# A change to a kernel

A Trainium2 kernel in Tile for eight cores. Each change is traced through the code before it is run; then its result is given, and at the end why.

## The inputs

From the reference program:

~~~python
D_MODEL = 1024
BATCH = 1
SEQ = 2048
DEPTH = 1
HEAD_DIM = 64
D_DIFF = D_MODEL // 2
D_DIL = D_MODEL - D_DIFF
DIFF_V_DIM = 2 * HEAD_DIM
N_HEADS_DIFF = D_DIFF // DIFF_V_DIM
N_HEADS_DIL = D_DIL // HEAD_DIM
D_MIX = D_DIFF + D_DIL
D_IN = 3 * D_DIFF + 3 * D_DIL
DIL_PATTERNS = ((128, 1), (512, 4), (2048, 16))
DIL_BLOCK = 64
Q_BLOCK = 128
D_FF = 4 * D_MODEL
D_PLE = 256
ROPE_THETA = 10000.0
NORM_EPS = 1e-6
SUBLN_EPS = 1e-5
NEG_INF = -1e30
kernel_name = "hybrid_diffattn_dilated_encoder_layer"
_drawn_inputs = setup_float32
def setup_float32(seed: int = 0) -> dict:
    key = jax.random.key(0)
    ks = jax.random.split(key, 20)
    f32 = jnp.float32
    nrm = lambda k, shape, s: jax.random.normal(k, shape, f32) * s
    gain = lambda k, shape: 1.0 + 0.05 * jax.random.normal(k, shape, f32)
    return {
        "x": jax.random.normal(ks[0], (BATCH, SEQ, D_MODEL), f32),
        "p": jax.random.normal(ks[1], (DEPTH, BATCH, SEQ, D_PLE), f32),
        "w_in": nrm(ks[2], (DEPTH, D_MODEL, D_IN), D_MODEL ** -0.5),
        "w_out": nrm(ks[3], (DEPTH, D_MIX, D_MODEL), D_MIX ** -0.5),
        "g_mix": gain(ks[4], (DEPTH, D_MODEL)),
        "lambda_q1": nrm(ks[5], (DEPTH, HEAD_DIM), 0.1),
        "lambda_k1": nrm(ks[6], (DEPTH, HEAD_DIM), 0.1),
        "lambda_q2": nrm(ks[7], (DEPTH, HEAD_DIM), 0.1),
        "lambda_k2": nrm(ks[8], (DEPTH, HEAD_DIM), 0.1),
        "g_subln": gain(ks[9], (DEPTH, DIFF_V_DIM)),
        "g_mlp": gain(ks[10], (DEPTH, D_MODEL)),
        "w_up": nrm(ks[11], (DEPTH, D_MODEL, D_FF), D_MODEL ** -0.5),
        "w_down": nrm(ks[12], (DEPTH, D_FF, D_MODEL), 0.5 * D_FF ** -0.5),
        "g_ple": gain(ks[13], (DEPTH, D_MODEL)),
        "w_ple_gate": nrm(ks[14], (DEPTH, D_MODEL, D_MODEL), D_MODEL ** -0.5),
        "w_ple_proj": nrm(ks[15], (DEPTH, D_PLE, D_MODEL), D_PLE ** -0.5),
        "g_final": gain(ks[16], (D_MODEL,)),
    }
def setup_float32(seed=0):
    import zlib
    import numpy as np
    out = dict(_drawn_inputs(seed))
    spreads = {}
    factors = {'lambda_q1': 8.0, 'lambda_k2': 3.149, 'g_ple': 7.338}
    for name, (base, spread) in spreads.items():
        noise = np.random.default_rng([zlib.crc32(name.encode()), seed]).standard_normal(out[name].shape)
        drawn = base * np.exp(spread * noise) if base else spread * noise
        out[name] = __import__('jax').numpy.asarray(drawn.astype(out[name].dtype))
    for name, factor in factors.items():
        out[name] = (out[name] * factor).astype(out[name].dtype)
    return out
def setup_inputs():
    return {k: jnp.asarray(v).astype(jnp.bfloat16) for k, v in setup_float32(0).items()}
~~~

## The kernel

This version passes the check below. Parts that the changes do not touch are left out, as marked.

~~~python
import math
import numpy as np
import ml_dtypes
import concourse.bass as bass
import concourse.tile as tile
from concourse import mybir
from concourse.replica_groups import get_cc_xor_peer_info
BF = mybir.dt.bfloat16
F = mybir.dt.float32
ACT = mybir.ActivationFunctionType
ALU = mybir.AluOpType
AX = mybir.AxisListType
RG = [list(range(8))]
S = 2048
D = 1024
def input_shard_spec():
    return {
        "x": (None, ("core_a", "core_b", "hbm"), None),
        "p": (None, None, ("core_a", "core_b", "hbm"), None),
    }
def _tables():
    bf = ml_dtypes.bfloat16
# ... lines 23 to 26 left out
    sinT = np.concatenate([-sin, sin, -sin, sin], axis=0)
    big = np.float32(3.3e38)
    pp = np.arange(128)[:, None]
    c = np.arange(256)[None, :]
    m = np.where((c >= pp) & (c <= pp + 128), big, 0.0)
    ma = np.concatenate([m[:, 128:256], m[:, 0:128], m, m, m], axis=1)
    m16 = np.where(np.abs(pp - np.arange(128)[None, :]) <= 64, big, 0.0)
    misc = np.concatenate([np.eye(128), m16, ma], axis=1)
    dl = np.abs(np.arange(3968)[None, :] - 1920 - pp)
    hit = (dl <= 64) | ((dl <= 256) & (dl % 4 == 0)) | ((dl <= 1024) & (dl % 16 == 0))
    win = np.where(hit, big, -big)
    return (
        np.concatenate([cosT, sinT], axis=0).astype(np.float32).astype(bf),
        np.concatenate([np.zeros(256), np.ones(2048), np.zeros(256), np.ones(4096), np.zeros(2048)])[None, :].repeat(2, axis=0).astype(np.float32).astype(bf),
        misc.astype(np.float32).astype(bf),
        win.astype(np.float32).astype(bf),
    )
def kernel(tc, ins, outs):
# ... lines 45 to 48 left out
    trig = nc.inline_tensor(trig_np, name="trig")
    misc_d = nc.inline_tensor(misc_np, name="misc_tab")
    pid = nc.gpsimd.partition_id()
    pid_sp = nc.sync.partition_id()
    KB = 1024
    from contextlib import ExitStack
    with ExitStack() as st:
# ... lines 56 to 58 left out
        sm = st.enter_context(tc.sbuf_pool(name="sm", bufs=4))
        pb = st.enter_context(tc.psum_pool(name="pb", bufs=4))
        po = st.enter_context(tc.psum_pool(name="po", bufs=4))
        dr = st.enter_context(tc.tile_pool(name="dr", bufs=1, space=bass.MemoryType.DRAM))
        def after(inst, prev):
            tc.add_manual_dep(
                inst.ins, prev.ins.name,
                mybir.DependencyInfo(mybir.DependencyClass.NoSync, mybir.DependencyReason.DATA), reason="order")
        loads = []
        def wload(out, in_):
            i = nc.sync.dma_start(out=out, in_=in_)
            loads.append(i)
            if len(loads) > 2:
                tc.add_manual_dep(
                    i.ins, loads[-3].ins.name,
                    mybir.DependencyInfo(mybir.DependencyClass.Sync, mybir.DependencyReason.DATA),
                    reason="bounded prefetch",
                )
            return i
        xin = sb.tile([128, 2, D], BF, name="xin")
        for c in range(2):
            nc.sync.dma_start(out=xin[:, c, :], in_=ins["x"][0, 128 * c:128 * c + 128, :])
        misc = sb.tile([128, 1280], BF, name="misc")
        ident, m16, ma = misc[:, 0:128], misc[:, 128:256], misc[:, 256:1280]
        growa = ov.tile([8, 128], BF, name="growa", offset=121 * KB)
        grow = ov.tile([32, 128], BF, name="grow", offset=122 * KB)
        nc.vector.memset(grow[:], 0.0)
        nc.scalar.dma_start(out=growa[:], in_=ins["g_mix"][0, :].rearrange("(k p) -> k p", p=128))
        nc.scalar.dma_start(out=misc[:, 0:128], in_=misc_d[:, 0:128])
        cs = ov.tile([128, 2, 256], BF, name="cs", offset=123 * KB)
        nc.gpsimd.dma_start(out=cs[:], in_=trig[:, bass.ds(pid * 256, 256)].rearrange("(a p) t -> p a t", a=2))
        win = {}
        order = [("kd", 512), ("qd", 0), ("kg", 2048), ("qg", 1536), ("vg", 2560), ("vd", 1024)]
        for i, (n, c0) in enumerate(order):
            t = ov.tile([128, 8, 512], BF, name=f"win_{n}", offset=8 * KB * i)
            win[n] = t
            for a_, b_ in ((0, 256), (256, 512)) if i == 0 else ((0, 512),):
                wload(t[:, :, a_:b_], ins["w_in"][0, :, c0 + a_:c0 + b_].rearrange("(k p) n -> p k n", p=128))
        nc.sync.dma_start(out=grow[0:8, :], in_=ins["g_mlp"][0, :].rearrange("(k p) -> k p", p=128))
        nc.sync.dma_start(out=grow[8:16, :], in_=ins["g_ple"][0, :].rearrange("(k p) -> k p", p=128))
        nc.sync.dma_start(out=grow[16:17, :], in_=ins["g_subln"][0:1, :])
        nc.sync.dma_start(out=misc[:, 128:1280], in_=misc_d[:, 128:1280])
        lamv = ov.tile([128, 4, 64], BF, name="lamv", offset=117 * KB)
        for i, n in enumerate(["lambda_q1", "lambda_q2", "lambda_k1", "lambda_k2"]):
            nc.sync.dma_start(out=lamv[:, i, :], in_=ins[n][0, :].partition_broadcast(128))
        gfin = sb.tile([128, D], BF, name="gfin")
        nc.sync.dma_start(out=gfin[:], in_=ins["g_final"][:].partition_broadcast(128))
        prow = ov.tile([128, 2, 256], BF, name="prow", offset=116 * KB)
        nc.sync.dma_start(out=prow[:], in_=ins["p"][0, 0].rearrange("(c p) e -> p c e", c=2))
        RX, RO, R4 = 128 * KB, 136 * KB, 64 * KB
        o = RO
        def at(shape, name, dt=BF, **kw):
            nonlocal o
            t = ov.tile(shape, dt, name=name, offset=o, **kw)
            n = 2 if dt == BF else 4
            for d in shape[1:]:
                n *= d
            o += (n + 31) // 32 * 32 * kw.get("bufs", 1)
            return t
        sK = at([64, 8, 2, 256], "sK")
        sQ = at([64, 8, 2, 2, 64], "sQ")
# ... lines 120 to 141 left out
        zt = ov.tile([128, 2, 64], BF, name="zt", offset=120 * KB)
        nc.vector.memset(zt[:], 0.0)
        vpad = dr.tile([2560, 64], BF, name="vpad")
        nc.sync.dma_start(out=Kd[64:66, :], in_=rows[:, 0:2560])
        nc.sync.dma_start(out=rK[64:66].rearrange("p s m r -> p (s m r)"), in_=rows[:, 2560:6656])
        nc.sync.dma_start(out=rQ[64:66].rearrange("p s m c i -> p (s m c i)"), in_=rows[:, 6656:8704])
        nc.sync.dma_start(out=Qd[64:66, :], in_=rows[:, 6656:8704])
        nc.sync.dma_start(out=vpad[0:256, :].rearrange("(t p) d -> p t d", p=128), in_=zt[:])
        nc.sync.dma_start(out=vpad[2304:2560, :].rearrange("(t p) d -> p t d", p=128), in_=zt[:])
        w_ple = ov.tile([128, 2, D], BF, name="w_ple_s", offset=RX + 4 * KB)
        wload(w_ple[:], ins["w_ple_proj"][0].rearrange("(k p) n -> p k n", p=128))
        nc.vector.memset(sV[:, :, :, 128:130], 1.0)
        def late_consts(after):
            def ms(ap, v):
                i = nc.gpsimd.memset(ap, v)
                tc.add_manual_dep(
                    i.ins, after.ins.name,
                    mybir.DependencyInfo(mybir.DependencyClass.Sync, mybir.DependencyReason.DATA), reason="norm first")
            ms(Kd[0:64, 0:256], 0.0)
# ... lines 161 to 168 left out
        gcol = sb.tile([128, 32], F, name="gcol")
        gsub = sb.tile([128, 1], F, name="gsub")
        neglam = sb.tile([128, 1], F, name="neglam")
        def gains(src, lo, n):
            gps = po.tile([128, 32], BF, name="one")
            nc.tensor.transpose(gps[:, 0:n], src[0:n, :], ident[0:n, 0:n])
            nc.vector.tensor_copy(gcol[:, lo:lo + n], gps[:, 0:n])
        def late_gains():
            gains(grow, 8, 24)
            nc.vector.tensor_scalar(gsub[:], gcol[:, 24:25], 1.0 - (0.8 - 0.6), None, op0=ALU.mult)
            lamp = ov.tile([128, 2, 64], F, name="lamp", offset=118 * KB)
            nc.vector.tensor_tensor(lamp[:], lamv[:, 0:2, :], lamv[:, 2:4, :], op=ALU.mult)
            lams = sb.tile([128, 2], F, name="lams")
            nc.vector.tensor_reduce(lams[:], lamp[:], axis=AX.X, op=ALU.add)
            lame = sb.tile([128, 2], F, name="lame")
            nc.scalar.activation(lame[:], lams[:], ACT.Exp)
            lam_init = 0.8 - 0.6 * math.exp(0.0)
            nc.vector.scalar_tensor_tensor(neglam[:], lame[:, 1:2], -lam_init, lame[:, 0:1], op0=ALU.add, op1=ALU.subtract)
        warm = ov.tile([128, 512], BF, name="warm", offset=114 * KB + 512)
        nc.vector.memset(warm[:], 0.0)
        wps = po.tile([128, 512], F, name="one")
        for _ in range(6):
            nc.tensor.matmul(wps[:], warm[:, 0:128], warm[:], start=True, stop=True)
        gains(growa, 0, 8)
        mhalf = sb.tile([128, 4], F, name="mhalf")
        nc.vector.memset(mhalf[:], -0.5)
        def rsqrt(out, in_, eps, n):
            t = sm.tile([128, n], F, name=f"rs_in{n}")
            nc.gpsimd.tensor_scalar(t[:], in_, eps, None, op0=ALU.add)
            return nc.gpsimd.tensor_tensor(out, t[:], mhalf[:, 0:n], op=ALU.pow)
        xT = ov.tile([128, 8, 256], BF, name="xT", offset=RX)
        rx = sb.tile([128, 2], F, name="rx")
        ssx = sm.tile([128, 2], F, name="ssx")
        for c in range(2):
            junk = ov.tile([128, D], BF, name="junk_in", offset=124 * KB)
            sq_i = nc.scalar.activation(junk[:], xin[:, c, :], ACT.Square, scale=1.0 / math.sqrt(D), accum_out=ssx[:, c:c + 1])
        for n in range(2):
            for c in range(2):
                tp = po.tile([128, 4, 128], BF, name="one")
                for k in range(4):
                    nc.tensor.transpose(tp[:, k, :], xin[:, c, 128 * (4 * n + k):128 * (4 * n + k) + 128], ident)
                if n and c:
                    for k in range(4):
                        after(nc.scalar.activation(xT[:, 4 + k, 128:256], tp[:, k, :], ACT.Copy, scale=gcol[:, 4 + k:5 + k]), sq_i)
                    continue
                nc.vector.tensor_tensor(
                    xT[:, 4 * n:4 * n + 4, 128 * c:128 * c + 128], tp[:],
                    gcol[:, 4 * n:4 * n + 4].unsqueeze(2).broadcast_to([128, 4, 128]), op=ALU.mult)
        rx_i = rsqrt(rx[:], ssx[:], 1e-6, 2)
        rhi = sm.tile([128, 2], BF, name="rhi")
        nc.vector.tensor_copy(rhi[:], rx[:])
        rlo = sm.tile([128, 2], BF, name="rlo")
        nc.vector.tensor_tensor(rlo[:], rx[:], rhi[:], op=ALU.subtract)
        rbc = po.tile([128, 2, 128], F, name="one")
        for c in range(2):
            nc.tensor.matmul(rbc[:, c, :], rhi[:, c:c + 1].broadcast_to([128, 128]), ident, start=True, stop=False)
            rbc_mm = nc.tensor.matmul(rbc[:, c, :], rlo[:, c:c + 1].broadcast_to([128, 128]), ident, start=False, stop=True)
        cs2 = sb.tile([128, 2, 256], BF, name="cs2")
        for a in range(2):
            cs2_i = nc.vector.tensor_tensor(cs2[:, a, :], cs[:, a, :], rbc[:].rearrange("p c t -> p (c t)"), op=ALU.mult)
        ropen = [0]
        raws = []
        ones2 = sb.tile([128, 2], BF, name="ones2")
        nc.vector.memset(ones2[:], 0.0)
        nc.vector.memset(ones2[0:64, 0:1], 1.0)
        nc.vector.memset(ones2[64:128, 1:2], 1.0)
        sqs = []
        kd_mm = [None]
        def rope_block(wt):
            i = ropen[0] % 2
            ropen[0] += 1
            raw = ov.tile([128, 4, 256], BF, name=f"raw{ropen[0]}", offset=(48 + 8 * i) * KB)
            sw = ov.tile([128, 4, 256], BF, name=f"sw{ropen[0]}", offset=(50 + 8 * i) * KB)
            m1 = ov.tile([128, 4, 256], BF, name=f"m1{ropen[0]}", offset=(52 + 8 * i) * KB)
            m2 = ov.tile([128, 4, 256], BF, name=f"m2{ropen[0]}", offset=(54 + 8 * i) * KB)
            for hh in range(2):
                e = slice(2 * hh, 2 * hh + 2)
                ps = pb.tile([128, 2, 256], F, name="big")
                for b in range(2):
                    for k in range(8):
                        mm = nc.tensor.matmul(ps[:, b, :], wt[:, k, 128 * (2 * hh + b):128 * (2 * hh + b) + 128], xT[:, k, :], start=(k == 0), stop=(k == 7))
                        if len(raws) < 2 and (hh or b):
                            after(mm, rbc_mm)
                        elif len(raws) == 2:
                            after(mm, kd_mm[0])
                        kd_mm[0] = mm if len(raws) < 2 else kd_mm[0]
                raws.append(nc.scalar.copy(raw[:, e, :], ps[:]))
                sq = ov.tile([128, 2, 256], BF, name="sq", offset=126 * KB, bufs=2)
                nc.scalar.activation(sq[:], raw[:, e, :], ACT.Square)
                sqs.append(sq)
                for g in range(4):
                    i_ = nc.vector.tensor_copy(sw[32 * g:32 * g + 32, e, :], raw[32 * (g ^ 1):32 * (g ^ 1) + 32, e, :])
                    if len(raws) <= 2:
                        after(i_, cs2_i)
                nc.vector.tensor_tensor(m1[:, e, :], raw[:, e, :], cs2[:, 0, :].unsqueeze(1).broadcast_to([128, 2, 256]), op=ALU.mult)
                norm_cols(sq, len(sqs) - 1)
                nc.vector.tensor_tensor(m2[:, e, :], sw[:, e, :], cs2[:, 1, :].unsqueeze(1).broadcast_to([128, 2, 256]), op=ALU.mult)
            return m1, m2
        def a2a(dst, src, pattern):
            with tc.collective(replica_groups=RG, shared_outs=[dst], sems=1) as cc:
                (recv,) = cc.sems
                inc = cc.remote_dma_broadcast_einops(dst, src, remote_sem=recv, rearrange=pattern)
                cc.wait_inc(recv, inc, acquire=[dst])
        PAT = "R p S f -> S p R f"
# ... lines 273 to 279 left out
        def norm_cols(sq, i):
            for b in range(2):
                for c in range(2):
                    nc.tensor.matmul(nps[0][:, c, 2 * (2 * i + b):2 * (2 * i + b) + 2], sq[:, b, 128 * c:128 * c + 128], ones2[:],
                                     start=True, stop=True)
        def norm_flags():
            nm = sm.tile([128, 2], F, name="nm")
            nc.vector.tensor_reduce(nm[:], nps[0][:], axis=AX.X, op=ALU.max)
            nc.vector.tensor_tensor(nm[:], nm[:], rx[:], op=ALU.mult)
            nmb = sm.tile([128, 2], F, name="nmb")
            nc.vector.tensor_tensor(nmb[:], nm[:], rx[:], op=ALU.mult)
            nc.vector.tensor_copy(sVd[:, :, :, 64], nmb[:].unsqueeze(1).broadcast_to([128, 8, 2]))
            nc.vector.tensor_copy(sVd[:, :, :, 65], nmb[:].unsqueeze(1).broadcast_to([128, 8, 2]))
        def v_block(wt, evac):
            for c in range(2):
                ps = po.tile([128, 512], F, name="one")
                for k in range(8):
                    nc.tensor.matmul(ps[:], xT[:, k, 128 * c:128 * c + 128], wt[:, k, :], start=(k == 0), stop=(k == 7))
                evac(c, ps)
        with tc.collective(replica_groups=RG, shared_outs=[dK, dQ, dKg, dQg, dV, dVg], sems=6) as cc:
            incs = {}
            def send(i, dst, src):
                incs[i] = cc.remote_dma_broadcast_einops(dst, src, remote_sem=cc.sems[i], rearrange=PAT)
            def wait(i, dst):
                cc.wait_inc(cc.sems[i], incs[i], acquire=[dst])
            nps[0] = po.tile([128, 2, 32], F, name="one")
            m1, m2 = rope_block(win["kd"])
            sK5 = sK[:].rearrange("p (h u) m r -> p h u m r", u=2)
            for m in range(2):
                q = slice(64 * m, 64 * m + 64)
                nc.vector.tensor_tensor(sK5[:, :, 0, m, :], m1[q], m2[q], op=ALU.add)
            nc.vector.tensor_copy(sK5[:, :, 1, :, :], sK5[:, :, 0, :, :])
            send(0, dK, sK[:].rearrange("p s m r -> p s (m r)"))
            late_consts(rx_i)
            m1, m2 = rope_block(win["qd"])
            for m in range(2):
                q = slice(64 * m, 64 * m + 64)
                for c in range(2):
                    v1 = m1[q, :, 128 * c:128 * c + 128].rearrange("p h (u i) -> p h u i", u=2)
                    v2 = m2[q, :, 128 * c:128 * c + 128].rearrange("p h (u i) -> p h u i", u=2)
                    ov_ = sQ[:, :, m, c, :].rearrange("p (h u) i -> p h u i", u=2)
                    nc.vector.tensor_tensor(ov_, v1, v2, op=ALU.add)
            send(1, dQ, sQ[:].rearrange("p s m c i -> p s (m c i)"))
            for i, n, dst, rdst in ((2, "kg", sDk, dKg), (3, "qg", sDq, dQg)):
                m1, m2 = rope_block(win[n])
                d4 = dst[:].rearrange("p (b u) r -> p b u r", u=2)
                for u in range(2):
                    q = slice(64 * u, 64 * u + 64)
                    nc.vector.tensor_tensor(d4[:, :, u, :], m1[q], m2[q], op=ALU.add)
                send(i, rdst, dst[:])
            norm_flags()
            wait(0, dK)
            wait(1, dQ)
            v_block(win["vg"], lambda c, ps: nc.scalar.activation(
                sVd[:, :, c, 0:64], ps[:].rearrange("p (h d) -> p h d", h=8), ACT.Copy, scale=rx[:, c:c + 1]))
            send(5, dVg, sVd[:].rearrange("p s c d -> p s (c d)"))
            late_gains()
            pT = sb.tile([128, 2, 256], BF, name="pT")
            tp = po.tile([128, 2, 256], BF, name="one")
            for c in range(2):
                for k in range(2):
                    nc.tensor.transpose(tp[:, k, 128 * c:128 * c + 128], prow[:, c, 128 * k:128 * k + 128], ident)
            nc.vector.tensor_copy(pT[:], tp[:])
            def vd_evac(c, ps):
                o_ = sV[:, :, c, 0:128].rearrange("p (h u) d -> p h u d", u=2)
                i_ = ps[:].rearrange("p (h d) -> p h d", h=4).unsqueeze(2).broadcast_to([128, 4, 2, 128])
                nc.scalar.activation(o_, i_, ACT.Copy, scale=rx[:, c:c + 1])
            v_block(win["vd"], vd_evac)
            send(4, dV, sV[:].rearrange("p s c d -> p s (c d)"))
            wait(2, dKg)
# ... lines 350 to 357 left out
        def ple_proj(c, n):
            if n == 0:
                ple[c] = sb.tile([128, D], BF, name=f"ple{c}")
            ps = po.tile([128, 512], F, name="one")
            for k in range(2):
                mm = nc.tensor.matmul(ps[:], pT[:, k, 128 * c:128 * c + 128], w_ple[:, k, 512 * n:512 * n + 512], start=(k == 0), stop=(k == 1))
            nc.vector.tensor_copy(ple[c][:, 512 * n:512 * n + 512], ps[:])
            return mm
        ple = [None, None]
        LIM = 480.0
        fm = sm.tile([128, 1], BF, name="fm")
        nc.vector.tensor_reduce(fm[:], rVd[:, :, 64], axis=AX.X, op=ALU.max)
        fT = po.tile([1, 128], BF, name="one")
        fT_mm = nc.tensor.transpose(fT[:], fm[:], ident)
        f1 = sm.tile([1, 1], F, name="f1")
        nc.vector.tensor_reduce(f1[:], fT[:], axis=AX.X, op=ALU.max)
        fi = sm.tile([1, 1], mybir.dt.int32, name="fi")
        nc.vector.tensor_scalar(fi[:], f1[:], LIM, None, op0=ALU.is_gt)
        after(ple_proj(0, 0), fT_mm)
        ple_proj(0, 1)
        ET = mybir.EngineType
        unsafe = nc.values_load(fi[0:1, 0:1], engines=[ET.PE, ET.DVE, ET.Activation, ET.SP], min_val=0, max_val=1)
        with tc.If(unsafe > 0):
            wtab = ov.tile([128, 3968], BF, name="wtab", offset=0)
            nc.sync.dma_start(out=wtab[:], in_=win_d[:, :])
            tmp = ov.tile([128, 4, 512], F, name="wtmp", offset=8 * KB)
            qc = ov.tile([64, 128], BF, name="qc", offset=o_pt + 10 * KB)
            m1_ = ov.tile([128, 32], F, name="m1_", offset=o_pt + 10 * KB + 768)
            for i in range(16):
                m, c, qt = i // 8, i // 4 % 2, i % 4
                nc.scalar.copy(qc[:].rearrange("p (s i) -> p s i", s=2), rQ[0:64, 2 * qt:2 * qt + 2, m, c, :])
                for g in range(4):
                    ps = pb.tile([128, 512], F, name="big")
                    nc.tensor.matmul(ps[:].rearrange("p (a r) -> p a r", a=2), qc[:], rK[0:64, 2 * g:2 * g + 2, m, :], start=True, stop=True)
                    nc.scalar.copy(tmp[:, g, :], ps[:])
                nc.vector.tensor_reduce(m1_[:, i:i + 1], tmp[:].rearrange("p a b -> p (a b)"), axis=AX.X, op=ALU.max)
            for qt in range(16):
                for g in range(4):
                    ps = pb.tile([128, 512], F, name="big")
                    nc.tensor.matmul(ps[:], Qd[0:64, 128 * qt:128 * qt + 128], Kd[0:64, 256 + 512 * g:768 + 512 * g], start=True, stop=True)
                    w0 = 1920 - 128 * qt + 512 * g
                    nc.vector.tensor_tensor(tmp[:, g, :], ps[:], wtab[:, w0:w0 + 512], op=ALU.min)
                nc.vector.tensor_reduce(m1_[:, 16 + qt:17 + qt], tmp[:].rearrange("p a b -> p (a b)"), axis=AX.X, op=ALU.max)
            mhl = ov.tile([128, 2, 32], BF, name="mhl", offset=o_pt + 10 * KB + 896)
            nc.vector.tensor_scalar(mhl[:, 0, :], m1_[:], -1.0, None, op0=ALU.mult)
            nc.vector.scalar_tensor_tensor(mhl[:, 1, :], m1_[:], -1.0, mhl[:, 0, :], op0=ALU.mult, op1=ALU.subtract)
            z = ov.tile([128, 66], BF, name="z", offset=o_pt + 11 * KB)
            nc.vector.memset(z[:], 0.0)
            for i in range(32):
                nc.vector.tensor_copy(z[:, 64:66], mhl[:, :, i])
                row = po.tile([66, 128], F, name="one")
                nc.tensor.matmul(row[:], z[:], ident, start=True, stop=True)
                if i < 16:
                    m, c, qt = i // 8, i // 4 % 2, i % 4
                    nc.scalar.copy(rQ[64:66, 2 * qt:2 * qt + 2, m, c, :], row[64:66, :].rearrange("p (s i) -> p s i", s=2))
                else:
                    nc.scalar.copy(Qd[64:66, 128 * (i - 16):128 * (i - 16) + 128], row[64:66, :])
        w_out = ov.tile([128, 8, D], BF, name="w_out_s", offset=RO)
        for hh in range(2):
            i_ = wload(w_out[:, 4 * hh:4 * hh + 4, :], ins["w_out"][0, 512 * hh:512 * hh + 512, :].rearrange("(k p) n -> p k n", p=128))
            if hh == 0:
                tc.add_manual_dep(
                    i_.ins, vst.ins.name,
                    mybir.DependencyInfo(mybir.DependencyClass.Sync, mybir.DependencyReason.DATA), reason="exchange first")
        w_up = []
        for i in range(8):
            t = ov.tile([128, 8, 512], BF, name=f"w_up{i}", offset=8 * KB * i)
            w_up.append(t)
            wload(t[:], ins["w_up"][0, :, 512 * i:512 * i + 512].rearrange("(k p) n -> p k n", p=128))
        rO = []
        last_so = [None]
        pending = []
        mix_in = []
        def diff_attn(c, hook=None, fill=None):
            accs = [po.tile([128, 3, 129], F, name="one") for _ in range(3)]
            first = [None] * 3
            def acc(i):
                return accs[i // 3][:, i % 3, :]
            seq = [None]
            def chain(i):
                if seq[0] is not None:
                    after(i, seq[0])
                seq[0] = i
            def scores(t):
                r, j = t // 2, t % 2
                pts, mms = [], []
                for m in range(2):
                    sp = pb.tile([128, 512], F, name="big")
                    mms.append(nc.tensor.matmul(
                        sp[:].rearrange("p (s i) -> p s i", s=8),
                        rK[:, r, m, 128 * j:128 * j + 128], rQ[:, :, m, c, :], start=True, stop=True))
                    pt = ov.tile([128, 512], BF, name="pt", offset=o_pt, bufs=8)
                    nc.scalar.activation(pt[:], sp[:], ACT.Exp, scale=0.125)
                    pts.append(pt)
                return pts, mms
            nxt = None if fill is None else scores(0)
            for t in range(16):
                if hook is not None:
                    hook(t)
                r, j = t // 2, t % 2
                ordered = fill is not None and t >= 10
                if fill is None:
                    pts, _ = scores(t)
                else:
                    pts = nxt[0]
                    if t < 15:
# ... lines 464 to 467 left out
                for qt in range(4):
                    for m in range(2):
                        b = (2 * qt + m) // 3
                        mm = nc.tensor.matmul(
                            acc(2 * qt + m), pts[m][:, 128 * qt:128 * qt + 128], rV[:, r, j, 0:129],
                            start=(first[b] is None), stop=(t == 15), skip_group_check=True)
                        if first[b] is None:
                            first[b] = mm
                        elif t == 0:
                            after(mm, first[b])
                        if ordered:
                            chain(mm)
            if fill is not None:
                for i in fill(15):
                    chain(i)
            aS = ov.tile([128, 9, 129], F, name=f"aS{c}", offset=RX if c == 0 else 99 * KB)
            for b in range(3):
                n = 3 if b < 2 else 2
                if b == 1:
                    e_ = nc.vector.tensor_copy(aS[:, 3 * b:3 * b + n, :], accs[b][:, 0:n, :])
                else:
                    nc.scalar.copy(aS[:, 3 * b:3 * b + n, :], accs[b][:, 0:n, :])
            if mix_in:
                after(e_, mix_in[-1])
            return aS
        class Norm:
            def __init__(self, c, aS):
                self.c, self.aS = c, aS
                self.od = ov.tile([128, 4, 128], F, name="od", offset=o_pt + 8 * KB)
                self.ss = sm.tile([128, 4], F, name="ss4")
            def gains(self, order=lambda i: i):
                self.rl = sm.tile([128, 9], F, name="rl")
                order(nc.vector.reciprocal(self.rl[:, 0:8].unsqueeze(2), self.aS[:, 0:8, 128:129]))
                self.rl2 = sm.tile([128, 4], F, name="rl2")
                order(nc.vector.tensor_scalar(self.rl2[:], self.rl[:, 0:8].rearrange("p (q m) -> p q m", m=2)[:, :, 1], neglam[:], None, op0=ALU.mult))
            def piece(self, qt, order=lambda i: i):
                aS, od, ss = self.aS, self.od, self.ss
                t2 = wk.tile([128, 128], F, name="t2")
                order(nc.vector.tensor_scalar(t2[:], aS[:, 2 * qt + 1, 0:128], self.rl2[:, qt:qt + 1], None, op0=ALU.mult))
                order(nc.vector.scalar_tensor_tensor(od[:, qt, :], aS[:, 2 * qt, 0:128], self.rl[:, 2 * qt:2 * qt + 1], t2[:], op0=ALU.mult, op1=ALU.add))
                junk = wk.tile([128, 128], BF, name="junk128", bufs=1)
                if self.c == 0:
                    order(nc.vector.scalar_tensor_tensor(junk[:], od[:, qt, :], 1.0 / 128.0, od[:, qt, :], op0=ALU.mult, op1=ALU.mult, accum_out=ss[:, qt:qt + 1]))
                else:
                    nc.scalar.activation(junk[:], od[:, qt, :], ACT.Square, scale=1.0 / math.sqrt(128.0), accum_out=ss[:, qt:qt + 1])
            def root(self):
                self.rs = sm.tile([128, 4], F, name="rs4")
                rsqrt(self.rs[:], self.ss[:], 1e-5, 4)
            def scaled(self, order=lambda i: i):
                on = ov.tile([128, 4, 128], BF, name="on", offset=o_pt + 10 * KB)
                order(nc.vector.tensor_tensor(on[:], self.od[:], self.rs[:].unsqueeze(2).broadcast_to([128, 4, 128]), op=ALU.mult))
                return on
        def diff_send(c, on):
            tp = pb.tile([128, 512], BF, name="big") if c == 0 else po.tile([128, 512], BF, name="one")
            for qt in range(4):
                nc.tensor.transpose(tp[:, 128 * qt:128 * qt + 128], on[:, qt, :], ident)
            so = ov.tile([128, 8, 64], BF, name="so", offset=o_pt + 11 * KB)
            last_so[0] = nc.vector.tensor_scalar(so[:].rearrange("p s i -> p (s i)"), tp[:], gsub[:], None, op0=ALU.mult)
            ro = sb.tile([128, 8, 64], BF, name=f"ro{c}")
            a2a(ro[:], so[:], "R p S f -> S p R f")
            rO.append(ro)
        dil_last = [None]
        def dil_attn(mid):
            acc = [po.tile([128, 512], F, name="one") for _ in range(4)]
            first = [None] * 4
            def kslice(c0, step):
                return Kd[:, c0:c0 + 127 * step + 1:step]
            def qslice(c0, step, n):
                return Qd[:, c0:c0 + (n - 1) * step + 1:step]
            tiles = []
# ... lines 538 to 555 left out
            for ti, (dil, g) in enumerate(tiles):
                mid(ti, mins)
                sp = pb.tile([128, 512], F, name="big")
# ... lines 559 to 565 left out
                pt_ = ov.tile([128, 512], BF, name="pt", offset=o_pt, bufs=8)
# ... lines 567 to 601 left out
            dN = ov.tile([128, 2, 512], F, name="dN", offset=R4 + 8 * KB)
            dL = ov.tile([128, 2, 512], F, name="dL", offset=o_v16)
# ... lines 604 to 608 left out
            def finish(c):
                rl = ov.tile([128, 2, 2, 128], F, name="rlD", offset=o_pt + 8 * KB)
                nc.vector.reciprocal(rl[:], d4[1][:, :, :, c, :])
                sD = ov.tile([64, 8, 128], BF, name=f"sDo{c}", offset=R4 + 2 * c * KB)
                for u in range(2):
                    q = slice(64 * u, 64 * u + 64)
                    dil_last[0] = nc.vector.tensor_tensor(sD[:, 4 * u:4 * u + 4, :].rearrange("p (j s) r -> p j s r", j=2), d4[0][q, :, :, c, :], rl[q],
                                            op=ALU.mult)
                rD = ov.tile([64, 8, 128], BF, name=f"rDo{c}", offset=R4 + (4 + 2 * c) * KB)
                a2a(rD[:], sD[:], "R p S f -> S p R f")
                return rD
            return finish
        mixD = [None, None]
        def mix(c, rD):
            mixD[c] = sb.tile([128, 4, 128], BF, name=f"mixD{c}")
            r4 = rD[:].rearrange("p (j u) r -> p j u r", u=2)
            nc.vector.tensor_copy(mixD[c][0:64], r4[:, :, 0, :])
            mix_in.append(nc.vector.tensor_copy(mixD[c][64:128], r4[:, :, 1, :]))
# ... lines 627 to 629 left out
        def transpose_half(hb, n, gbase, dst, tp=None):
            if tp is None:
                tp = po.tile([128, 4, 128], BF, name="one")
            mms = [nc.tensor.transpose(tp[:, k, :], hb[:, 128 * k:128 * k + 128], ident) for k in range(4)]
            g = gcol[:, gbase + 4 * n:gbase + 4 * n + 4].unsqueeze(2).broadcast_to([128, 4, 128])
            nc.vector.tensor_tensor(dst[:, 4 * n:4 * n + 4, :], tp[:], g, op=ALU.mult)
            return mms
        r2 = [None, None]
        def out_mm(c, n, ks, ps):
            mms = []
            for k in ks:
                lhsT = rO[c][:, 2 * k:2 * k + 2, :].rearrange("p s i -> p (s i)") if k < 4 else mixD[c][:, k - 4, :]
                mms.append(nc.tensor.matmul(ps[:], lhsT, w_out[:, k, 512 * n:512 * n + 512], start=(k == 0), stop=(k == 7)))
            return mms
        def out_add(c, n, ps):
            if h[c] is None:
                h[c] = sb.tile([128, D], F, name=f"h{c}")
                hT[c] = wk.tile([128, 8, 128], BF, name="hT")
            s_ = slice(512 * n, 512 * n + 512)
            hb = wk.tile([128, 512], BF, name="hb")
            nc.vector.tensor_tensor(hb[:], ps[:], xin[:, c, s_], op=ALU.add)
            nc.vector.tensor_tensor(h[c][:, s_], ps[:], xin[:, c, s_], op=ALU.add)
            return hb
        def out_half(c, n):
            ps = po.tile([128, 512], F, name="one")
            mm = out_mm(c, n, range(8), ps)[-1]
            return mm, transpose_half(out_add(c, n, ps), n, 8, hT[c])[-1]
        class OutFill:
            def __call__(self, t):
                if t == 10:
                    self.ps = po.tile([128, 512], F, name="one")
# ... lines 661 to 665 left out
                if t == 12:
                    return transpose_half(self.hb, 0, 8, hT[0], pb.tile([128, 4, 128], BF, name="big"))
                if t == 13:
                    self.ps = po.tile([128, 512], F, name="one")
# ... lines 670 to 674 left out
                return transpose_half(self.hb, 1, 8, hT[0], pb.tile([128, 4, 128], BF, name="big"))
        def sumsq(c):
            ss = sm.tile([128, 2], F, name="ss2")
            for n in range(2):
                junk = wk.tile([128, 512], BF, name="junk512", bufs=1)
                nc.scalar.activation(junk[:], h[c][:, 512 * n:512 * n + 512], ACT.Square, scale=1.0 / math.sqrt(D), accum_out=ss[:, n:n + 1])
            return ss
        def out_norm(c):
            ss = sumsq(c)
            t = sm.tile([128, 1], F, name="r2in")
            nc.vector.tensor_scalar(t[:], ss[:, 0:1], ss[:, 1:2], 1e-6, op0=ALU.add, op1=ALU.add)
            r2[c] = sb.tile([128, 1], F, name=f"r2_{c}")
            nc.vector.reciprocal(r2[c][:], t[:])
        def up(c, mid=None):
            uT[c] = ov.tile([128, 32, 128], BF, name=f"uT{c}", offset=RX if c == 0 else RO)
            for f in range(8):
                if mid is not None:
                    mid(f)
                ps = po.tile([128, 4, 128], F, name="one")
# ... lines 694 to 707 left out
                rl = wk.tile([128, 4, 128], BF, name="relu")
                nc.scalar.activation(rl[:], ps[:], ACT.Relu)
                nc.vector.tensor_tensor(uT[c][:, 4 * f:4 * f + 4, :], rl[:], rl[:], op=ALU.mult)
        DN = list(range(8, 16)) + list(range(0, 8)) + list(range(16, 32))
# ... lines 712 to 714 left out
        def down(c):
            parts = [(0, 512), (512, 1024)] if c == 0 else [(0, 512), (512, 768), (768, 1024)]
            def spare():
                return pb.tile([128, 4, 128], BF, name="big") if c else None
            hT2[c] = wk.tile([128, 8, 128], BF, name="hT")
            ss = sm.tile([128, 3], F, name="ss2")
            hb = None
            for i, (a_, b_) in enumerate(parts):
                ps = pb.tile([128, b_ - a_], F, name="big")[:]
# ... lines 724 to 728 left out
                if i < 2:
                    hb = wk.tile([128, 512], BF, name="hb")
                nc.vector.scalar_tensor_tensor(hb[:, a_ % 512:a_ % 512 + b_ - a_], ps, r2[c][:], h[c][:, a_:b_], op0=ALU.mult, op1=ALU.add)
                nc.vector.scalar_tensor_tensor(h[c][:, a_:b_], ps, r2[c][:], h[c][:, a_:b_], op0=ALU.mult, op1=ALU.add)
                junk = wk.tile([128, 512], BF, name="junk512", bufs=1)
                nc.scalar.activation(junk[:, 0:b_ - a_], h[c][:, a_:b_], ACT.Square, scale=1.0 / math.sqrt(D), accum_out=ss[:, i:i + 1])
            t = sm.tile([128, 1], F, name="rgin")
# ... lines 736 to 738 left out
            rg[c] = sm.tile([128, 1], F, name="rg")
            nc.gpsimd.tensor_tensor(rg[c][:], t[:], mhalf[:, 0:1], op=ALU.pow)
            return mm, lambda: transpose_half(hb, 1, 16, hT2[c], spare())
        GROUPS = [[[1, 2, 3], [4, 5, 6, 7]], [[1], [2, 4], [5, 6], [3], [7]]]
        GP = [(256 * i, 256 * i + 256) for i in range(4)]
        def gate_mm(c, i, kk):
            a_, b_ = GP[i]
            if kk == 0:
                gps_[c][i] = po.tile([128, b_ - a_], F, name="one")
            return [nc.tensor.matmul(gps_[c][i][:], hT2[c][:, k, :], w_gate[:, k, a_:b_], start=(k == 0), stop=(k == 7))
                    for k in range(4 * kk, 4 * kk + 4)]
        def gate_post(c, cc, sems):
            sg = ov.tile([128, D], BF, name=f"sg{c}", offset=RO + (12 + 2 * c) * KB)
            hg = ov.tile([128, D], F, name=f"hg{c}", offset=32 * KB + 4 * c * KB)
            ss = sm.tile([128, 4], F, name="ss3")
            for i, (a_, b_) in enumerate(GP):
# ... lines 755 to 758 left out
                junk = wk.tile([128, 512], BF, name="junk512", bufs=1)
# ... lines 760 to 765 left out
            t = sm.tile([128, 1], F, name="rgin")
            nc.gpsimd.tensor_scalar(t[:], ss[:, 0:1], ss[:, 3:4], 1e-6, op0=ALU.add, op1=ALU.add)
            r = sm.tile([128, 1], F, name="rg")
            nc.gpsimd.tensor_tensor(r[:], t[:], mhalf[:, 0:1], op=ALU.pow)
            ob = ov.tile([128, D], BF, name=f"ob{c}", offset=RO + (8 + 2 * c) * KB)
# ... lines 771 to 793 left out
        def ple_hook(t):
            if t == 1:
                ple_proj(1, 0)
                ple_proj(1, 1)
# ... lines 798 to 800 left out
            def order(i):
                after(i, mins[-2])
# ... lines 803 to 815 left out
        def load_dn(i):
            t = ov.tile([128, 4, D], BF, name=f"w_dn{i}", offset=(64 + 8 * i) * KB)
            w_dn[i] = t
            return wload(t[:], ins["w_down"][0, 512 * i:512 * i + 512, :].rearrange("(k p) n -> p k n", p=128))
        def held_dn(i, prev):
            d = load_dn(i)
            tc.add_manual_dep(
                d.ins, prev.ins.name,
                mybir.DependencyInfo(mybir.DependencyClass.Sync, mybir.DependencyReason.DATA), reason="exchange first")
        rDs = [None, None]
        def hook(t):
            if t == 1:
                rDs[0] = dil_finish(0)
                mix(0, rDs[0])
                held_dn(2, mix_in[0])
        aS1 = diff_attn(1, hook=hook, fill=OutFill())
        out_norm(0)
        def up_mid(f):
            if f == 2:
                rDs[1] = dil_finish(1)
                for i in (3, 1, 0):
                    held_dn(i, dil_last[0])
            if f == 4:
                norm1 = Norm(1, aS1)
                norm1.gains()
                for qt in range(4):
                    norm1.piece(qt)
                norm1.root()
                diff_send(1, norm1.scaled())
# ... lines 845 to 847 left out
        w_gate = sb.tile([128, 8, D], BF, name="w_gate_s")
        for hh in range(2):
# ... lines 850 to 854 left out
        _, fin = down(0)
        up(1, lambda f: fin() if f == 1 else None)
        gas = [[], []]
        for c in range(2):
            o = 16 * c
            for i, g in enumerate(GROUPS[c]):
                gas[c].append(ov.tile([128, len(g), D], BF, name=f"ga{c}{i}", offset=o * KB))
# ... lines 862 to 876 left out
~~~

## The check

Each version is built for the chip and then run in the instruction-level simulator with its race detector on. The run must end, and the outputs must be finite and agree with the reference within bounds. A version can fail by a data race, a semaphore race, a deadlock, NaN or inf, wrong values, a read of memory that it has not written, or a refusal by the build. The simulator fills memory that was never written with NaN and refuses most reads of bytes that still belong to an earlier tile. Tile gives a tile its slot at its first write; tiles of one tag take their slots in the order in which the code first writes them, while other ready work may be reordered; a deadlock over slots is found when the kernel is built. The race detector takes semaphore waits and drains, with what follows from them, as order. Queue order serves between TensorE's matmuls and transposes, except in the row-tile case below; on another engine it does not order a compute instruction's write after an earlier compute instruction's read, whatever the distance. It also counts as data races, when nothing orders them, two engines on one PSUM bank and 32-partition quadrant, reads included; two matmuls from different row tiles of one tiling mode into one bank and quadrant; and two Pool instructions in which different Q7 cores both read or both write the same 16 partitions, the cores being counted from each operand's start partition. A wait on an engine's compute instruction covers its earlier compute instructions. Most reads of SBUF or PSUM bytes last written under another tensor's name are refused, padding included.

## Change 1, to the kernel above

~~~diff
--- before.py
+++ after.py
@@ -83,8 +83,8 @@
         growa = ov.tile([8, 128], BF, name="growa", offset=121 * KB)
         grow = ov.tile([32, 128], BF, name="grow", offset=122 * KB)
         nc.vector.memset(grow[:], 0.0)
+        nc.scalar.dma_start(out=misc[:, 0:128], in_=misc_d[:, 0:128])
         nc.scalar.dma_start(out=growa[:], in_=ins["g_mix"][0, :].rearrange("(k p) -> k p", p=128))
-        nc.scalar.dma_start(out=misc[:, 0:128], in_=misc_d[:, 0:128])
         cs = ov.tile([128, 2, 256], BF, name="cs", offset=123 * KB)
         nc.gpsimd.dma_start(out=cs[:], in_=trig[:, bass.ds(pid * 256, 256)].rearrange("(a p) t -> p a t", a=2))
         win = {}
@@ -92,8 +92,11 @@
         for i, (n, c0) in enumerate(order):
             t = ov.tile([128, 8, 512], BF, name=f"win_{n}", offset=8 * KB * i)
             win[n] = t
-            for a_, b_ in ((0, 256), (256, 512)) if i == 0 else ((0, 512),):
-                wload(t[:, :, a_:b_], ins["w_in"][0, :, c0 + a_:c0 + b_].rearrange("(k p) n -> p k n", p=128))
+            if i == 0:
+                for j in range(4):
+                    loads.append(nc.sync.dma_start(out=t[:, 2 * j:2 * j + 2, :], in_=ins["w_in"][0, 256 * j:256 * j + 256, c0:c0 + 512].rearrange("(k p) n -> p k n", p=128)))
+            else:
+                wload(t[:], ins["w_in"][0, :, c0:c0 + 512].rearrange("(k p) n -> p k n", p=128))
         nc.sync.dma_start(out=grow[0:8, :], in_=ins["g_mlp"][0, :].rearrange("(k p) -> k p", p=128))
         nc.sync.dma_start(out=grow[8:16, :], in_=ins["g_ple"][0, :].rearrange("(k p) -> k p", p=128))
         nc.sync.dma_start(out=grow[16:17, :], in_=ins["g_subln"][0:1, :])
@@ -189,7 +192,6 @@
         wps = po.tile([128, 512], F, name="one")
         for _ in range(6):
             nc.tensor.matmul(wps[:], warm[:, 0:128], warm[:], start=True, stop=True)
-        gains(growa, 0, 8)
         mhalf = sb.tile([128, 4], F, name="mhalf")
         nc.vector.memset(mhalf[:], -0.5)
         def rsqrt(out, in_, eps, n):
@@ -199,21 +201,36 @@
         xT = ov.tile([128, 8, 256], BF, name="xT", offset=RX)
         rx = sb.tile([128, 2], F, name="rx")
         ssx = sm.tile([128, 2], F, name="ssx")
-        for c in range(2):
+        def square_x(c):
             junk = ov.tile([128, D], BF, name="junk_in", offset=124 * KB)
-            sq_i = nc.scalar.activation(junk[:], xin[:, c, :], ACT.Square, scale=1.0 / math.sqrt(D), accum_out=ssx[:, c:c + 1])
-        for n in range(2):
-            for c in range(2):
-                tp = po.tile([128, 4, 128], BF, name="one")
+            return nc.scalar.activation(junk[:], xin[:, c, :], ACT.Square, scale=1.0 / math.sqrt(D), accum_out=ssx[:, c:c + 1])
+        prev = square_x(0)
+        for n, c in ((0, 0), (1, 0), (0, 1), (1, 1)):
+            tp = po.tile([128, 4, 128], BF, name="one")
+            for k in range(4):
+                nc.tensor.transpose(tp[:, k, :], xin[:, c, 128 * (4 * n + k):128 * (4 * n + k) + 128], ident)
+            if (n, c) == (1, 0):
+                gains(growa, 0, 8)
+            if (n, c) == (0, 1):
                 for k in range(4):
-                    nc.tensor.transpose(tp[:, k, :], xin[:, c, 128 * (4 * n + k):128 * (4 * n + k) + 128], ident)
-                if n and c:
-                    for k in range(4):
-                        after(nc.scalar.activation(xT[:, 4 + k, 128:256], tp[:, k, :], ACT.Copy, scale=gcol[:, 4 + k:5 + k]), sq_i)
-                    continue
-                nc.vector.tensor_tensor(
-                    xT[:, 4 * n:4 * n + 4, 128 * c:128 * c + 128], tp[:],
-                    gcol[:, 4 * n:4 * n + 4].unsqueeze(2).broadcast_to([128, 4, 128]), op=ALU.mult)
+                    i_ = nc.scalar.activation(xT[:, k, 128:256], tp[:, k, :], ACT.Copy, scale=gcol[:, k:k + 1])
+                    after(i_, prev)
+                    prev = i_
+                continue
+            nc.vector.tensor_tensor(
+                xT[:, 4 * n:4 * n + 4, 128 * c:128 * c + 128], tp[:],
+                gcol[:, 4 * n:4 * n + 4].unsqueeze(2).broadcast_to([128, 4, 128]), op=ALU.mult)
+        after(square_x(1), prev)
+        kd_ps = [pb.tile([128, 2, 256], F, name="big") for _ in range(2)]
+        kd_mm = [[None, None], None]
+        for k in range(8):
+            for hh in range(2):
+                for b in range(2):
+                    mm = nc.tensor.matmul(kd_ps[hh][:, b, :], win["kd"][:, k, 128 * (2 * hh + b):128 * (2 * hh + b) + 128], xT[:, k, :],
+                                          start=(k == 0 and b == 0), stop=(k == 7), skip_group_check=True)
+                    if kd_mm[1] is not None:
+                        after(mm, kd_mm[1])
+                    kd_mm[1] = mm
         rx_i = rsqrt(rx[:], ssx[:], 1e-6, 2)
         rhi = sm.tile([128, 2], BF, name="rhi")
         nc.vector.tensor_copy(rhi[:], rx[:])
@@ -221,7 +238,8 @@
         nc.vector.tensor_tensor(rlo[:], rx[:], rhi[:], op=ALU.subtract)
         rbc = po.tile([128, 2, 128], F, name="one")
         for c in range(2):
-            nc.tensor.matmul(rbc[:, c, :], rhi[:, c:c + 1].broadcast_to([128, 128]), ident, start=True, stop=False)
+            i_ = nc.tensor.matmul(rbc[:, c, :], rhi[:, c:c + 1].broadcast_to([128, 128]), ident, start=True, stop=False)
+            after(i_, kd_mm[1])
             rbc_mm = nc.tensor.matmul(rbc[:, c, :], rlo[:, c:c + 1].broadcast_to([128, 128]), ident, start=False, stop=True)
         cs2 = sb.tile([128, 2, 256], BF, name="cs2")
         for a in range(2):
@@ -233,8 +251,7 @@
         nc.vector.memset(ones2[0:64, 0:1], 1.0)
         nc.vector.memset(ones2[64:128, 1:2], 1.0)
         sqs = []
-        kd_mm = [None]
-        def rope_block(wt):
+        def rope_block(wt, done=None):
             i = ropen[0] % 2
             ropen[0] += 1
             raw = ov.tile([128, 4, 256], BF, name=f"raw{ropen[0]}", offset=(48 + 8 * i) * KB)
@@ -243,15 +260,15 @@
             m2 = ov.tile([128, 4, 256], BF, name=f"m2{ropen[0]}", offset=(54 + 8 * i) * KB)
             for hh in range(2):
                 e = slice(2 * hh, 2 * hh + 2)
-                ps = pb.tile([128, 2, 256], F, name="big")
-                for b in range(2):
-                    for k in range(8):
-                        mm = nc.tensor.matmul(ps[:, b, :], wt[:, k, 128 * (2 * hh + b):128 * (2 * hh + b) + 128], xT[:, k, :], start=(k == 0), stop=(k == 7))
-                        if len(raws) < 2 and (hh or b):
-                            after(mm, rbc_mm)
-                        elif len(raws) == 2:
-                            after(mm, kd_mm[0])
-                        kd_mm[0] = mm if len(raws) < 2 else kd_mm[0]
+                if done is not None:
+                    ps = done[hh]
+                else:
+                    ps = pb.tile([128, 2, 256], F, name="big")
+                    for b in range(2):
+                        for k in range(8):
+                            mm = nc.tensor.matmul(ps[:, b, :], wt[:, k, 128 * (2 * hh + b):128 * (2 * hh + b) + 128], xT[:, k, :], start=(k == 0), stop=(k == 7))
+                            if len(raws) == 2:
+                                after(mm, rbc_mm)
                 raws.append(nc.scalar.copy(raw[:, e, :], ps[:]))
                 sq = ov.tile([128, 2, 256], BF, name="sq", offset=126 * KB, bufs=2)
                 nc.scalar.activation(sq[:], raw[:, e, :], ACT.Square)
@@ -303,7 +320,7 @@
             def wait(i, dst):
                 cc.wait_inc(cc.sems[i], incs[i], acquire=[dst])
             nps[0] = po.tile([128, 2, 32], F, name="one")
-            m1, m2 = rope_block(win["kd"])
+            m1, m2 = rope_block(win["kd"], kd_ps)
             sK5 = sK[:].rearrange("p (h u) m r -> p h u m r", u=2)
             for m in range(2):
                 q = slice(64 * m, 64 * m + 64)
~~~

### Trace

1. The diff in order, contents only.
 - Scalar DMA queue: the `misc[:, 0:128]` load now precedes the `growa` load.
 - `win_kd` load: four DMAs `t[:, 2*j:2*j+2, :]` replace two column halves; `loads` holds 4 entries after i = 0.
 - `gains(growa, 0, 8)` leaves its place after the six warm matmuls. It touches pool `po` tag "one", `growa`, `ident`, `gcol[:, 0:8]`.
 - The squares become `square_x(c)`. The transposes run in order (0,0), (1,0), (0,1), (1,1), with `gains` called inside. This touches `tp` (tag "one"), `xT`, `gcol`, `ssx`, `junk_in`.
 - A new k-outer "kd" matmul loop writes two "big" tiles.
 - `rbc` matmuls are queued behind the last kd matmul.
 - `rope_block` gains `done`, skips its matmuls for kd, and orders the first qd half behind `rbc_mm`.
 - The call becomes `rope_block(win["kd"], kd_ps)`.

2. Scalar DMAs. Does swapping two loads lose an order? They write different tiles, `misc` columns 0 to 127 and `growa`, and each reader depends on its own load. The transposes need `ident`; `gains` needs `growa` and `ident`. No bytes are shared, so the swap changes only time.

3. The `win_kd` load. Trips j = 0, 1, 3 write k-slices 0:2, 2:4, 6:8 from rows 0:256, 256:512, 768:1024, columns `c0:c0 + 512` with c0 = 512. The source view `(k p) n -> p k n` with p = 128 gives [128, 2, 512], which matches the destination. The four pieces cover all eight k. For the next weight, `wload` appends a fifth entry and depends on `loads[-3]`, index 2, an earlier DMA on the same list. Each wait is on a DMA issued earlier, so no cycle arises. Full coverage closes this hunk.

4. The transpose loop, first trip, (n, c) = (0, 0). `tp` takes a "one" slot and four transposes fill it from `xin[:, 0, 0:512]`. The test `if (n, c) == (1, 0)` is false and `(0, 1)` is false. Control reaches
 `nc.vector.tensor_tensor(xT[:, 0:4, 0:128], tp[:], gcol[:, 0:4]...broadcast_to([128, 4, 128]), op=ALU.mult)`.
 Who has written `gcol[:, 0:4]` by then?
 `gcol = sb.tile([128, 32], F, name="gcol")` only names the tile. The printed writer is `nc.vector.tensor_copy(gcol[:, lo:lo + n], gps[:, 0:n])` inside `gains`. Its calls are two: `late_gains`, which writes columns 8 to 31 much later, and the moved `gains(growa, 0, 8)`. The old call after the warm matmuls is deleted.

5. Second trip, (1, 0). Four transposes go to a new `tp`, then `gains(growa, 0, 8)` runs: a transpose of `growa` and a copy to `gcol[:, 0:8]`. The evacuation of this trip reads `gcol[:, 4:8]`, now written. So the call stands after the first trip's read in code order, by one trip.

6. Could scheduling put the copy in front of the first multiply? Tile draws dependencies from the order in which accesses are traced. A read traced first and a write traced second make a write-after-read edge, which holds the copy behind the multiply. No `after` call reverses it, and both are on VectorE. The multiply therefore uses four columns of `gcol` with no producer on every schedule. Could the bytes hold something legitimate from elsewhere? Most reads of bytes last written under another name are refused, this VectorE read among them, and bytes never written hold NaN in the simulator. Either way the read is of memory this kernel has not written as `gcol`. The tile also has no write at that point to give it a slot. Finding: an unwritten read in the first trip.

7. Third trip, (0, 1): four ScalarE copies into `xT[:, k, 128:256]` use `scale=gcol[:, k:k + 1]`, k = 0 to 3, which follow `gains` in trace order. Fourth trip, (1, 1): VectorE writes `xT[:, 4:8, 128:256]`. Together the trips cover k 0 to 7 and both 128-column halves. The fp32 [128, 1] scale is a legal ScalarE pointer operand. ScalarE order: square 0, copies, then `after(square_x(1), prev)`; `prev` needs nothing from square 1, so no cycle.

8. Slots of tag "one", four in all: wps, tp(0,0), tp(1,0), gps, then tp(0,1) reuses the slot of wps, whose last access is the sixth warm matmul. tp(1,1) needs tp(0,0) released by its multiply. `rbc` and `nps` follow. With the read of step 4 set aside, each release needs only earlier work, so the tag does not deadlock by itself.

9. The kd loop. `kd_ps[hh]` is [128, 2, 256] fp32, 2048 bytes, one bank each, two of the four "big" banks. For bank 0: k = 0, b = 0 has start=True; k = 0, b = 1 has start=False; k = 1 to 7 have start=False. The Trainium skill's PSUM page says a first matmul with the flag clears the bits of the whole 2 KiB bank on the quadrants written, and a later matmul without it overwrites where the bit is clear. So b = 1 overwrites at k = 0, and every later k adds. Is the order fixed? `after(mm, kd_mm[1])` chains all 32 matmuls on TensorE, and that engine's matmuls complete in program order. The last trip, k = 7, sets stop for both halves. The sums are right given a valid `xT`.

10. `rbc`: both start matmuls follow `kd_mm[1]`. The `rbc` matmuls need `rhi` and `rlo`, hence `rx`, hence square 1, none of which needs `rbc`. Both c groups share one bank but run one after another to completion, with the second start clearing bits, not data. `rbc_mm` is the last one and is defined before `rope_block` uses it.

11. `rope_block(win["kd"], kd_ps)`: for hh = 0, 1, `ps = done[hh]`, read by `nc.scalar.copy`. The qd call enters with `len(raws) == 2`, so its first 16 matmuls get `after(mm, rbc_mm)`, an earlier instruction. `kd_mm[0]` is no longer used in the printed lines. The "big" slots of qd take the two free banks, then those released by the raw copies. No fault here.

12. Weighing. Everything but steps 4 to 6 holds. The read of `gcol[:, 0:4]` precedes its only writer in code order, is the first evacuation of the kernel, and does not depend on schedule. If such bytes were let through, NaN would spread into `xT[:, 0:4, 0:128]` and then the outputs, but the unwritten read itself comes first. The forecast is a failure by a read of memory that was never written.

Verdict before the run: it reads memory that it has not written, or goes out of bounds (chance of passing: 3 in 100).

### Result

The version read memory that it had not written, or went out of bounds.

~~~text
concourse.bass_interp.WorkerFailure: Worker process crashed during simulation: 1 (exit code 1), 2 (exit code 1), 3 (exit code 1), 4 (exit code 1), 5 (exit code 1), 6 (exit code 1), 7 (exit code 1), 8 (exit code 1)
Worker 1 raised RuntimeError: Attempt to read data for sbuf tensor gcol_184 (id: 37) accessed memory that's uninitialized
(The other workers' errors are in this exception's `raised`, and on stderr.)
~~~

## Trying a fix

Steps 4 to 6 found this fault: the message's uninitialized sbuf tensor `gcol_184` is the `gcol[:, 0:4]` that trip (0, 0) reads. `gains(growa, 0, 8)` has to be traced before that multiply. Trip (0, 0) is the earliest place that keeps `xin` transposes ahead of it.

~~~diff
--- before.py
+++ after.py
@@ -210,5 +210,5 @@
             for k in range(4):
                 nc.tensor.transpose(tp[:, k, :], xin[:, c, 128 * (4 * n + k):128 * (4 * n + k) + 128], ident)
-            if (n, c) == (1, 0):
+            if (n, c) == (0, 0):
                 gains(growa, 0, 8)
             if (n, c) == (0, 1):
~~~

The copy into `gcol[:, 0:8]` now precedes all readers in trace order, so Tile makes each wait for it. Tag "one" is first written as wps, tp(0,0), gps, tp(1,0); tp(0,1) and tp(1,1) then reuse slots whose last readers need nothing later. The kd loop has yet to run with a valid `xT`: its shared-bank accumulation and its `after` chain could hide a second fault, but steps 8 to 11 hold, so a pass is likely. Chance of passing: 88 in 100.

The patched version passed the check.

The run confirms the patched version in the simulator; it was not run on a chip. The patch cures the fault by tracing the writer before its first reader. It gives up one thing: the `xin` transposes of trip (1, 0) no longer precede the `growa` transpose in the code. The try's "steps 8 to 11 hold" is too wide: `rope_block` for qd opens two "big" tiles, so it needs no released slot. No hunk was tested alone.

## Why change 1 failed

The rule that decides, that a VectorE read of bytes never written is refused, comes from the check and the message. Before the change, `gains(growa, 0, 8)` stood after the six warm matmuls, traced before every read of `gcol`, and that protected these lines.

A chip would be harmed too, by the code: the multiply would scale `xT[:, 0:4, 0:128]` by whatever bytes lay there instead of the `g_mix` gains (not run).

The trace in hindsight. The forecast was right. Step 4 decided it by asking who had written `gcol[:, 0:4]` before the first multiply; step 6 closed the way out through reordering.

One detail is false. Step 11 lets the "big" slots of qd take the two free banks and then those released by the raw copies. `rope_block` opens only two "big" tiles a call, so qd takes just the two free banks, and the kg call is the first to need the released ones. The forecast does not rest on it.

The pass of the patched version bears out, for the simulator, steps 9 and 10 on the k-outer kd sums and the `rbc` order. The patched version writes gps before tp(1,0), so its slots differ from those of step 8; but the failing version reached the simulation, and a deadlock over slots would have been found at the build.

To carry over. When a call that writes a table is moved into a loop behind a condition on the trip, run by hand every trip up to and including the one that makes the call, and check that each reader in them of what the call writes is traced after the call, unless an earlier write covers it.
